# A change to a kernel

A Trainium2 kernel in raw Bass. Each change is traced through the code before it is run; then its result is given, and at the end why.

## The inputs

From the reference program:

~~~python
D_MODEL = 1024
BATCH = 1
SEQ = 512
DEPTH = 4
N_MIXERS = 3
N_NSA = (DEPTH + 2) // 3
N_SGU = (DEPTH + 1) // 3
N_POOL = DEPTH // 3
RMS_EPS = 1e-6
LN_EPS = 1e-5
NEG_INF = -1e30
FORCE_SCORE = 1e9
NSA_HEADS = 16
NSA_KV_GROUPS = 4
NSA_HPG = NSA_HEADS // NSA_KV_GROUPS
NSA_HEAD_DIM = D_MODEL // NSA_HEADS
CMP_BLOCK = 32
CMP_STRIDE = 16
CMP_HIDDEN = 4 * NSA_HEAD_DIM
SEL_BLOCK = 64
SEL_TOPN = 16
WINDOW = 512
NSA_QBLOCK = 64
NSA_IN = NSA_HEADS * NSA_HEAD_DIM + 6 * NSA_KV_GROUPS * NSA_HEAD_DIM + 3 * NSA_HEADS
ROPE_THETA = 500000.0
ROPE_DIM = NSA_HEAD_DIM // 4
SGU_GROUPS = 8
SGU_WIDTH = D_MODEL
SGU_GROUP_DIM = SGU_WIDTH // SGU_GROUPS
SGU_CHUNK = 128
POOL_WINDOWS = (2, 4, 8, 16)
POOL_GROUPS = len(POOL_WINDOWS)
POOL_WIDTH = D_MODEL
POOL_GROUP_DIM = POOL_WIDTH // POOL_GROUPS
FFN_HIDDEN = -(-8 * D_MODEL // (3 * 256)) * 256
kernel_name = 'hybrid_nsa_gmlp_pool_swiglu_trunk'
~~~

The reference program's inputs, by name, type and shape:

~~~text
x: float32 [1, 512, 1024]
positions: int32 [1, 512]
mix_norm: float32 [4, 1024]
ffn_norm: float32 [4, 1024]
final_norm: float32 [1024]
nsa_w_in: float32 [2, 1024, 2608]
nsa_cmp_pos_k: float32 [2, 32, 64]
nsa_cmp_k_w1: float32 [2, 2048, 256]
nsa_cmp_k_w2: float32 [2, 256, 64]
nsa_cmp_pos_v: float32 [2, 32, 64]
nsa_cmp_v_w1: float32 [2, 2048, 256]
nsa_cmp_v_w2: float32 [2, 256, 64]
nsa_w_out: float32 [2, 1024, 1024]
sgu_w_in: float32 [1, 1024, 2048]
sgu_ln_g: float32 [1, 1024]
sgu_ln_b: float32 [1, 1024]
sgu_w_s: float32 [1, 8, 128, 128]
sgu_b_s: float32 [1, 8, 128]
sgu_w_out: float32 [1, 1024, 1024]
pool_w_in: float32 [1, 1024, 1024]
pool_w_grp: float32 [1, 4, 256, 256]
pool_scale: float32 [1, 1024]
pool_w_out: float32 [1, 1024, 1024]
ffn_w_gate_up: float32 [4, 1024, 5632]
ffn_w_down: float32 [4, 2816, 1024]
~~~

## The kernel

This version passes the check below. Parts that the changes do not touch are left out, as marked.

~~~python
from contextlib import ExitStack
import numpy as np
import concourse.bass as bass
from concourse import mybir
F32 = mybir.dt.float32
F32R = mybir.dt.float32r
BF16 = mybir.dt.bfloat16
I32 = mybir.dt.int32
ALU = mybir.AluOpType
ACT = mybir.ActivationFunctionType
AX = mybir.AxisListType
P = 128
S = 512
D = 1024
MT = D // P
TT = S // P
HEADS, GROUPS, DH = 16, 4, 64
NCMP = 32
# ... lines 19 to 21 left out
RING = 4
RAW = 2
AHEAD = RING - 1
KCW = S + 16
POOL_PAD = 16
RMS_EPS, LN_EPS, NEG = 1e-6, 1e-5, -1e30
# ... lines 28 to 31 left out
(VC, KC, KS, KWIN, MIXED, GATE, W2, V, NSA_OUT) = (0, 2, 4, 6, 8, 24, 25, 26, 30)
# ... lines 33 to 37 left out
KEY_DMAS = 32
# ... lines 39 to 55 left out
PAR_COLS = _at
GATES = 3 * HEADS
CON = {"ident": 0, "causal": P, "tril": P + S, "cmask": 2 * P + S, "halves": 2 * P + S + TT * P,
       "end": 2 * P + S + TT * P + GATES}
CON_COLS = CON["end"]
class Plan:
    def __init__(self, mixers):
        self.mixers = mixers
        self.mix, self.ffn, self.nsa = [], [], []
        b = a = 0
        for kind, _ in mixers:
# ... lines 67 to 81 left out
        return sum(1 for c in self.plain if c < self.ffn[l])
    def plain_use(self, b):
        return sum(1 for c in self.plain if c <= b and c % RING == b % RING)
    def out_block(self, l):
        kind = self.mixers[l][0]
        return self.mix[l] + {"nsa": NSA_OUT, "sgu": SGU_OUT, "pool": POOL_OUT}[kind]
# ... lines 88 to 90 left out
    def norm_blocks(self, n):
        return self.out_block(n // 2) if n % 2 else self.part_block(n // 2 - 1, 2)[1]
ITEMS = GROUPS * TT
# ... lines 94 to 100 stand in the diff
        n = HEADS_PER_PACK[t_of(i)]
        out += [(i, 0, 1)] + [(i, r, n) for r in range(1, 9, n)]
# ... lines 103 to 123 stand in the diff
        return [(br, r // 2 + j) for j in range(2) for br in range(2)]
    return [((r + k - 1) // 4, (r + k - 1) % 4) for k in range(n)]
# ... lines 126 to 135 stand in the diff
    plan = Plan(mixers)
    ctx = ExitStack()
    with ctx:
        home = {}
        def sb(name, shape, dt):
            t = ctx.enter_context(nc.sbuf_tensor(name, shape, dt))
            home[name] = nc.sbuf_base - 4 * int(np.prod(shape[1:]))
            return t
        def over(name, shape, base, at, dt=F32):
            return nc.alloc_sbuf_tensor_at(name, shape, dt, offset=home[base] + 4 * at)
        def sem(name):
            return ctx.enter_context(nc.semaphore(name))
        x = sb("x", [P, MT, S], F32)
        xs_hi = sb("xs_hi", [P, MT, S], F32R)
        xs_lo = sb("xs_lo", [P, MT, S], F32R)
# ... lines 151 to 155 left out
        mix_hi = sb("mix_hi", [P, MT, S], F32R)
        mix_lo = sb("mix_lo", [P, MT, S], F32R)
# ... lines 158 to 160 left out
        vstat = sb("vstat", [P, S], F32)
        work = sb("work", [P, 2, S], F32)
        work2 = sb("work2", [P, 2, S], F32)
        rope = sb("rope", [P, 2, S], F32)
        vbd_all = sb("vbd_all", [P, GROUPS, 4, VW], F32)
        vcf = sb("vcf", [P, DH], F32)
# ... lines 167 to 172 stand in the diff
        causal_b = sb("causal_b", [P, S], BF16)
# ... lines 174 to 180 stand in the diff
        ncols = sb("ncols", [P, 2, 2 * TT], F32)
        lstd = sb("lstd", [P, 4, TT], F32)
        attn = over("attn", [P, MT, S], "xs_lo", 0)
        branch = over("branch", [P, 4, 4 * DH], "xs_hi", 4 * S)
# ... lines 185 to 188 left out
        xg = over("xg", [P, MT, S], "xs_hi", 0)
        bank = [ctx.enter_context(nc.psum_tensor(f"bank{i}", [P, S], F32)) for i in range(4)]
        pair = ctx.enter_context(nc.psum_tensor("bank45", [P, 2, S], F32))
# ... lines 192 to 201 stand in the diff
        key_lo = hid_lo[:, :, :].rearrange("p (r g) t -> p r g t", r=2)
        stage_hi, stage_lo = mix_hi[:, 0:4, :], mix_hi[:, 4:8, :]
        kc2 = big[:, :].rearrange("p (v g t) -> p v g t", v=2, g=GROUPS)
        qf = big[:, 0:MT * S].rearrange("p (m t) -> p m t", m=MT)
# ... lines 206 to 212 left out
        con = big[:, 0:CON_COLS]
# ... lines 214 to 218 left out
        def f32(ap):
            return ap.bitcast(F32)
# ... lines 221 to 235 left out
        block_done = sem("block_done")
# ... lines 237 to 246 left out
        con_ready, ones_ready, rope_step, rope_sin = (sem(n) for n in (
            "con_ready", "ones_ready", "rope_step", "rope_sin"))
        tab_ready = sem("tab_ready")
        rot_a, rot_b, rotated = sem("rot_a"), sem("rot_b"), sem("rotated")
        kc_rows, stage_hi_ready, stage_lo_ready, key_full = (sem(n) for n in (
            "kc_rows", "stage_hi_ready", "stage_lo_ready", "key_full"))
        kc_pad = sem("kc_pad")
        cm_full, ch_full, ch_turned, ch_ready = (sem(n) for n in (
            "cm_full", "ch_full", "ch_turned", "ch_ready"))
        kcmp_hi, vcmp_full = sem("kcmp_hi"), sem("vcmp_full")
        vbd_zero, vbd_ready, val_ones, val_done = (sem(n) for n in (
            "vbd_zero", "vbd_ready", "val_ones", "val_done"))
        gate_turned, gate_ready, gate_masked = sem("gate_turned"), sem("gate_ready"), sem("gate_masked")
# ... lines 260 to 266 stand in the diff
        v_gelu, ln_step, ln_var, ln_std, vn_ready, row_sums = (sem(n) for n in (
            "v_gelu", "ln_step", "ln_var", "ln_std", "vn_ready", "row_sums"))
        ws_masked, bias_ready, u_gelu, mixed, sv_ready, mix_full, mix_hi_ready, mix_lo_ready = (
            sem(n) for n in ("ws_masked", "bias_ready", "u_gelu", "mixed", "sv_ready", "mix_full",
                             "mix_hi_ready", "mix_lo_ready"))
        pool_step, d_full, d_hi, d_lo, grp_done, y_hi, y_lo, z_pad = (sem(n) for n in (
            "pool_step", "d_full", "d_hi", "d_lo", "grp_done", "y_hi", "y_lo", "z_pad"))
        last_square, most_squares, xg_ready, x_turned, y_act, y_dve = (sem(n) for n in (
            "last_square", "most_squares", "xg_ready", "x_turned", "y_act", "y_dve"))
# ... lines 276 to 285 stand in the diff
        def rows_to(n):
            return sum(1 for k in rows if k <= n)
        def cols_to(n):
            return sum(1 for k in range(n + 1) if k not in rows)
        rows = [n for n in range(plan.norms - 1) if n % 2 or mixers[n // 2][0] == "sgu"]
# ... lines 291 to 294 left out
        def wait_past(eng, sem_, value):
            if not (type(value) is int and value <= 0):
                eng.wait_ge(sem_, value)
# ... lines 298 to 310 left out
        block = ctx.enter_context(nc.Block())
        @block.sync
        def _(sp):
# ... lines 314 to 350 left out
        def _(gp):
# ... lines 352 to 364 left out
            def nsa(l, a):
                for c in range(8):
                    v, k0 = c // 4, 4 * (c % 4)
                    gp.wait_ge(kc_rows, 16 * a + 8 * (v + 1))
                    rows = bass.AP(tensor=big, offset=v * GROUPS * KCW + 2 * k0,
                                   ap=[[2 * GROUPS * KCW, P], [2, 4], [KCW, GROUPS], [16, NCMP]])
                    at = PAR["pos"] + 32 * plan.mixers[l][1] + 16 * v + k0
                    bias = bass.AP(tensor=par, offset=at, ap=[[PAR_COLS, P], [1, 4], [0, GROUPS], [0, NCMP]])
                    nc.gpsimd.tensor_tensor(cm[:, v, bass.ts(c % 4, S)].rearrange("p (k g n) -> p k g n", k=4, g=GROUPS),
                                            rows, bias, ALU.add).then_inc(cm_full, 1)
# ... lines 375 to 384 stand in the diff
                        nc.gpsimd.tensor_copy(vbd_all[NCMP * j:NCMP * (j + 1), g, j, 0:DH],
                                              vcf[NCMP * g:NCMP * (g + 1), :]).then_inc(vbd_ready, 1)
            def columns(n):
                k = cols_of.index(n) + 1
                gp.wait_ge(row_ready, n + 1)
                gp.dma_start(rows_at[k:k + 1, :], rrow[0:1, :]).then_inc(row_saved, 16)
                gp.wait_ge(row_saved, 16 * k)
                gp.dma_start(rcol[:, :, 0], rows_at[k, :].rearrange("(t p) -> p t", p=P),
# ... lines 393 to 406 stand in the diff
                gp.memset(vbd_all[NCMP * j:NCMP * (j + 1), :, j, DH:VW], 1.0).then_inc(vbd_zero, 1)
            gp.wait_ge(vbd_zero, 5)
# ... lines 409 to 419 left out
        def _(act):
# ... lines 421 to 449 left out
            def row(n):
# ... lines 451 to 502 left out
            def nsa(l, a):
# ... lines 504 to 563 left out
                nc.scalar.activation(vcf[:, :], bank[(B + W2) % RING][:, P:P + DH], ACT.Copy).then_inc(vcmp_full, 1)
                act.wait_ge(key_full, 16 * KEY_DMAS * (a + 1))
                for j in range(4):
                    if j == 3:
                        act.wait_ge(gate_turned, a + 1)
                        for t in range(TT):
# ... lines 570 to 579 stand in the diff
                nc.scalar.activation(rope[:, 1, :], work2[:, 0, :], ACT.Sin, scale=col("sign", 0)).then_inc(rope_sin, 1)
                nc.scalar.activation(rope[:, 0, :], tmp[:, 2, :], ACT.Sin).then_inc(rope_sin, 1)
            def queries_high(a, i):
                g, t = i // TT, t_of(i)
                for h in range(2):
# ... lines 585 to 611 stand in the diff
                    nc.scalar.activation(mix_hi[:, 2 * g:2 * g + 2, bass.ts(t, P)],
# ... lines 613 to 623 stand in the diff
                        out_high(i)
            def sgu(l):
                B, n = plan.mix[l], norm_of_mixer(l)
                for half in range(2):
# ... lines 628 to 640 left out
                    for t in range(TT):
                        src = bank[4 + t] if half else bank[(B + t) % RING]
# ... lines 643 to 696 left out
            nc.scalar.activation(ident[:, :], con[:, CON["ident"]:CON["ident"] + P], ACT.Copy).then_inc(con_ready, 1)
# ... lines 698 to 703 stand in the diff
                                 ).then_inc(con_ready, 1)
            nc.scalar.activation(cmask_b[:, :, :].rearrange("p a b -> p (a b)"),
                                 con[:, CON["cmask"]:CON["cmask"] + TT * P], ACT.Copy).then_inc(con_ready, 1)
            a = 0
            for l, (kind, _) in enumerate(plan.mixers):
                if kind == "nsa":
                    nsa(l, a)
                    a += 1
                elif kind == "sgu":
# ... lines 713 to 730 left out
        def _(dve):
# ... lines 732 to 896 left out
            def nsa(l, a):
# ... lines 898 to 969 left out
                nc.vector.tensor_tensor(kc[:, :, 1, :],
                                        bank[(B + W2) % RING][:, 0:P].rearrange("p (g n) -> p g n", g=GROUPS),
# ... lines 972 to 981 stand in the diff
                        dve.wait_ge(val_done, (TT - 1) * a + t + 1)
                    else:
                        dve.wait_ge(block_done, B + V + 4)
                    nc.vector.tensor_scalar(val[:, t, :, 0:DH],
                                            bank[4 + t][:, :].rearrange("p (b c) -> p b c", c=DH),
                                            rcol[:, t, 0:1], None, ALU.mult).then_inc(taken, 1)
                dve.wait_ge(gate_ready, 4 * (a + 1))
# ... lines 989 to 995 stand in the diff
                for h in range(2):
                    dve.wait_ge(q_hi_ready, 2 * (ITEMS * a + i) + h + 1)
                    nc.vector.scalar_tensor_tensor(
                        out=q_by_half[g][64 - 64 * h:128 - 64 * h, h, :, bass.ts(t, P)],
                        in0=qf[64 * h:64 * h + 64, 2 * g:2 * g + 2, bass.ts(t, P)], scalar=DH ** -0.5,
# ... lines 1001 to 1042 stand in the diff
                    dve.wait_ge(den_step, 4 * (i0 + i) + 2)
                    wait_past(dve, cs_added, i0 + i)
                    nc.vector.tensor_tensor(
                        branch[:, 0:2, :].rearrange("p c (j v) -> p c j v", v=DH), o[:, :, :, 0:DH],
                        d.unsqueeze(3).broadcast_to([P, 2, 4, DH]), ALU.mult).then_inc(cs_scaled, 1)
                def normalize_w(i):
# ... lines 1049 to 1055 stand in the diff
                    dve.wait_ge(den_step, 4 * (i0 + i) + 4)
                    wait_past(dve, osum_ready, i0 + i)
                    nc.vector.tensor_tensor(
                        branch[:, 2, :].rearrange("p (j v) -> p j v", v=DH), o[:, :, 0:DH],
                        d.unsqueeze(2).broadcast_to([P, 4, DH]), ALU.mult).then_inc(w_scaled, 1)
                def out_low(i):
                    g, t = i // TT, t_of(i)
                    tiles = (slice(None), slice(2 * g, 2 * g + 2), bass.ts(t, P))
                    dve.wait_ge(o_hi_ready, i0 + i + 1)
# ... lines 1065 to 1083 stand in the diff
                        out_low(i)
            def sgu(l):
# ... lines 1086 to 1254 left out
        def _(pe):
            def mm(out_, w, v, start, stop):
                return nc.tensor.matmul(out_, w, v, start=start, stop=stop)
# ... lines 1258 to 1375 left out
            def nsa(l, a):
# ... lines 1377 to 1383 left out
                def rows(k):
                    if k == 2:
                        norm_row(n)
# ... lines 1387 to 1392 left out
                for j in range(MIXED):
                    first = B + j == 0
# ... lines 1395 to 1439 left out
                last.then_inc(block_done, 1)
                def turn_gates():
                    pe.wait_ge(taken, B + V)
                    for t in range(TT):
# ... lines 1444 to 1468 stand in the diff
                            mm(dst[:, bass.ts(j, 2 * NCMP)], q_home[g][:, j, bass.ts(t, P)],
                               kc[:, g, :, :].rearrange("p c n -> p (c n)"), j == 0, False)
                        last = mm(dst[:, 0:2 * P].rearrange("p (j c n) -> p j c n", j=4, c=2)[:, :, 0, :], ident_b[:, :],
# ... lines 1472 to 1516 stand in the diff
                    wait_past(pe, o_lo_ready, i0 + i)
# ... lines 1518 to 1554 stand in the diff
                    out_part(2, 0, 2)
                    pe.wait_ge(o_lo_ready, i0 + ITEMS)
# ... lines 1557 to 1563 stand in the diff
                pe.wait_ge(var_ready, n + 1)
# ... lines 1565 to 1596 left out
            def pool(l):
                B = plan.mix[l]
                n0 = norm_of_mixer(l)
# ... lines 1600 to 1607 left out
                for n in range(MT):
                    m, dst = grouped(l, n)
# ... lines 1610 to 1639 left out
            def turn(k):
                h, t = turned[k]
                pe.wait_ge(xg_ready, 4 * (h + 1))
                if turned_in[k] < RING:
                    pe.wait_ge(taken, plan.blocks - (s_end - turned_in[k]) % RING)
                if turned_in[k] == 5:
                    pe.wait_ge(most_squares, 1)
                if turned_in[k] == 6:
                    pe.wait_ge(var_ready, n + 1)
                for m in range(4):
                    last = nc.tensor.transpose(bank[turned_in[k]][:, bass.ts(m, P)], xg[:, 4 * h + m, bass.ts(t, P)],
                                               ident[:, :])
                last.then_inc(x_turned, 1)
# ... lines 1653 to 1670 left out
    for l, (kind, j) in enumerate(mixers):
# ... lines 1672 to 1696 left out
        both = np.stack([gate, lin], axis=1)
# ... lines 1698 to 1733 left out
    con = np.zeros((P, CON_COLS), np.float32)
# ... lines 1735 to 1748 left out
    plan = Plan(mixers)
# ... lines 1750 to 1765 left out
~~~

## The check

Each version is built for the chip and then run in the instruction-level simulator with its race detector on. The run must end, and the outputs must be finite and agree with the reference within bounds. A version can fail by a data race, a semaphore race, a deadlock, NaN or inf, wrong values, a read of memory that it has not written, or a refusal by the build. The simulator fills memory that was never written with NaN and refuses most reads of bytes that still belong to an earlier tile. The race detector takes semaphore waits and drains, with what follows from them, as order. Queue order serves between TensorE's matmuls and transposes, except in the row-tile case below; on another engine it does not order a compute instruction's write after an earlier compute instruction's read, whatever the distance. It also counts as data races, when nothing orders them, two engines on one PSUM bank and 32-partition quadrant, reads included; two matmuls from different row tiles of one tiling mode into one bank and quadrant; and two Pool instructions in which different Q7 cores both read or both write the same 16 partitions, the cores being counted from each operand's start partition. A wait on an engine's compute instruction covers its earlier compute instructions. Most reads of SBUF or PSUM bytes last written under another tensor's name are refused, padding included.

## Change 1, to the kernel above

~~~diff
--- before.py
+++ after.py
@@ -94,7 +94,7 @@
 HEADS_PER_PACK = (4, 2, 1, 1)
 VW = DH + 1
 def t_of(i):
-    return TT - 1 - i % TT
+    return i if i < TT else TT - 1 - i % TT
 def packs_of_layer():
     out = []
     for i in range(ITEMS):
@@ -103,21 +103,38 @@
     return out
 PACKS = packs_of_layer()
 NPACKS = len(PACKS)
-FIRST = [next(p for p, k in enumerate(PACKS) if k[0] == i) for i in range(ITEMS)]
-LAST_S = [max(p for p, k in enumerate(PACKS) if k[0] == i and (k[1] <= 4 or not t_of(i))) for i in range(ITEMS)]
-LAST_IN = [max(p for p in range(NPACKS) if p % 2 == k) for k in range(2)]
-LAST_W = [max(p for p, k in enumerate(PACKS) if k[0] == i) for i in range(ITEMS)]
-UPTO = [sum(1 if PACKS[q][1] == 0 else PACKS[q][2] for q in range(p)) for p in range(NPACKS + 1)]
-TURN, MULT = 2, 3
-SCALE, SUM_T, OUT_T = MULT + 1, MULT + 3, MULT + 4
-Q_HI = 5
-STEPS = NPACKS + OUT_T + 1
-EARLY, LATE = 2, 4
-BY_DVE = [False for _ in PACKS]
-DVE_PACKS = sum(BY_DVE)
-ACT_PACKS = NPACKS - DVE_PACKS
-def rank(p):
-    return sum(1 for k in range(p + 1) if BY_DVE[k] == BY_DVE[p])
+def blocks_of_layer():
+    out = []
+    for i in range(ITEMS):
+        out += [(i, -1, 0)] + [(i, br, kb) for br in range(2) for kb in range(t_of(i) + 1)]
+    return out
+def turns_of_layer():
+    out = []
+    for i in range(ITEMS):
+        mine = [("pack", p) for p in range(NPACKS) if PACKS[p][0] == i]
+        out += mine[:2] + ([("rows", i - 1)] if i else []) + mine[2:]
+    return out + [("rows", ITEMS - 1)]
+def diagonal(b):
+    return BLOCKS[b][1] >= 0 and BLOCKS[b][2] == t_of(BLOCKS[b][0])
+BLOCKS = blocks_of_layer()
+NBLOCKS = len(BLOCKS)
+FIRST_B = [BLOCKS.index((i, -1, 0)) for i in range(ITEMS)]
+LAST_S = [BLOCKS.index((i, 0, t_of(i))) for i in range(ITEMS)]
+LAST_W = [BLOCKS.index((i, 1, t_of(i))) for i in range(ITEMS)]
+TURNS = turns_of_layer()
+HEAD = 4
+def step_of(k):
+    if k < HEAD:
+        return k // 2 - 2
+    return max((k - HEAD) // 2, (4 * (k - 13)) // 5)
+TURNS_AT = {s: [k for k in range(len(TURNS)) if step_of(k) == s] for s in range(-2, NBLOCKS + 1)}
+TURN_OF_PACK = [TURNS.index(("pack", p)) for p in range(NPACKS)]
+TURN_OF_ROWS = [TURNS.index(("rows", i)) for i in range(ITEMS)]
+LAG = 3
+SCALE, SUM_T, OUT_T = LAG + 1, LAG + 3, LAG + 4
+Q_HI = 4
+QUERIES_AT = [step_of(TURN_OF_PACK[next(p for p in range(NPACKS) if PACKS[p][0] == i)]) - Q_HI for i in range(ITEMS)]
+STEPS = NBLOCKS + OUT_T + 1
 def units(p):
     i, r, n = PACKS[p]
     if t_of(i) == 0:
@@ -126,10 +143,10 @@
 def pack_width(p):
     i, r, n = PACKS[p]
     return P if r == 0 else n * P * (t_of(i) + 1)
-def score_bank(l0, p):
-    return (l0 + p % 2) % RING
-def turn_bank(l0, p):
-    return (l0 + 2 + p % 2) % RING
+def score_bank(l0, k):
+    return (l0 + k % 2) % RING
+def turn_bank(l0, b):
+    return (l0 + 2 + b % 2) % RING
 def items_at(s, marks, lag):
     return [i for i in range(ITEMS) if marks[i] + lag == s]
 def build(nc, x_in, positions, stream, params, consts, b_s, out, mixers=MIXERS):
@@ -167,6 +184,7 @@
         par = sb("par", [P, PAR_COLS], F32)
         ident = sb("ident", [P, P], F32)
         tril = sb("tril", [P, P], BF16)
+        allowed = sb("allowed", [P, P], BF16)
         ones = sb("ones", [P, P], F32R)
         halves = sb("halves", [P, GATES], F32)
         ident_b = sb("ident_b", [P, P], BF16)
@@ -174,7 +192,8 @@
         cmask_b = sb("cmask_b", [P, TT, P], BF16)
         kc = sb("kc", [P, GROUPS, 2, NCMP], F32R)
         gates = sb("gates", [P, TT, 3, HEADS], F32)
-        nmax = sb("nmax", [P, 4, 4], F32)
+        nmax_c = sb("nmax_c", [P, 4], F32)
+        prob_c = sb("prob_c", [P, 4, P], F32)
         rden = sb("rden", [P, 3, 4], F32)
         bnst = sb("bnst", [P, TT, 2, 6], F32)
         mv = sb("mv", [P, TT, 2], F32)
@@ -192,10 +211,14 @@
         bank += [pair[:, 0, :], pair[:, 1, :]]
         bank += [ctx.enter_context(nc.psum_tensor(f"bank{i}", [P, S], F32)) for i in (6, 7)]
         tmp = tmp_all[:, 0:4 * S].rearrange("p (k t) -> p k t", k=4)
-        q_home = [mix_hi[:, 4:8, :], mix_hi[:, 4:8, :], xs_hi[:, 0:4, :], xs_hi[:, 0:4, :]]
+        q_home = [mix_hi[:, 4:8, :], mix_lo[:, 4:8, :], xs_hi[:, 0:4, :], xs_hi[:, 0:4, :]]
         q_by_half = [q.rearrange("p (jj h) t -> p h jj t", h=2) for q in q_home]
         val = tmp_all[:, :].rearrange("p (t b c) -> p t b c", t=TT, c=VW)
-        prob, pt = attn[:, 0:4, :], attn[:, 4:8, :]
+        pt = attn[:, 4:8, :]
+        qa = over("qa", [P, 3, S], "xs_lo", 0, F32R)
+        qa_by_half = qa[0:DH, :, :].rearrange("p s (jj h t) -> p s h jj t", jj=2, h=2)
+        nmax = over("nmax", [P, 2, 4, DH], "vstat", 0)
+        unused = over("unused", [P, 2, S], "xs_lo", 3 * S, BF16)
         osum = branch[:, 3, :]
         vbd = [vbd_all[:, g, :, :].rearrange("p j v -> p (j v)") for g in range(GROUPS)]
         key_hi = hid_hi[:, :, :].rearrange("p (r g) t -> p r g t", r=2)
@@ -260,7 +283,10 @@
         q_hi_ready, q_lo_ready = sem("q_hi_ready"), sem("q_lo_ready")
         score_ready, max_ready, cmax_ready, prob_ready = (sem(n) for n in (
             "score_ready", "max_ready", "cmax_ready", "prob_ready"))
-        prob_t, pt_act, pt_dve, pv_done = sem("prob_t"), sem("pt_act"), sem("pt_dve"), sem("pv_done")
+        key_pad, allowed_ready, nmax_zero, rows_turned, rows_ready, qa_ready = (sem(n) for n in (
+            "key_pad", "allowed_ready", "nmax_zero", "rows_turned", "rows_ready", "qa_ready"))
+        block_ready, pt_ready, pt_masked, pv_done = (sem(n) for n in (
+            "block_ready", "pt_ready", "pt_masked", "pv_done"))
         den_step, cs_scaled, w_scaled, cs_added, osum_ready = (sem(n) for n in (
             "den_step", "cs_scaled", "w_scaled", "cs_added", "osum_ready"))
         osum_t, o_hi_ready, o_lo_ready = sem("osum_t"), sem("o_hi_ready"), sem("o_lo_ready")
@@ -276,10 +302,12 @@
         s_end = (plan.blocks - 1) % RING
         turned = [(h, t) for h in range(2) for t in range(TT)]
         turned_in = [4, 7, (s_end + 1) % RING, (s_end + 2) % RING, (s_end + 3) % RING, s_end, 5, 6]
-        def wait_copied(eng, a, p):
-            if p >= 0:
-                eng.wait_ge(pt_dve if BY_DVE[p] else pt_act,
-                            a * (DVE_PACKS if BY_DVE[p] else ACT_PACKS) + rank(p))
+        def wait_turn(eng, a, k):
+            kind, n = TURNS[k]
+            if kind == "pack":
+                eng.wait_ge(max_ready, NPACKS * a + n + 1)
+            else:
+                eng.wait_ge(rows_ready, ITEMS * a + n + 1)
         rows_at = nc.dram_tensor("rows_at", (len(mixers), S), F32).ap()
         def norm_steps(n):
             return sum(3 if by_row(k) else 5 for k in range(n))
@@ -375,10 +403,20 @@
                 for j in range(KS, MIXED):
                     for stage, key, ready in ((stage_hi, key_hi, stage_hi_ready), (stage_lo, key_lo, stage_lo_ready)):
                         gp.wait_ge(ready, 4 * a + j - KS + 1)
+                        gp.wait_ge(block_done, plan.mix[l] + MIXED + 2 * (2 * (j - KS) + (stage is stage_lo)) - 2)
                         for half in range(2):
                             for h in range(2):
                                 gp.dma_start(key[64 * h:64 * h + 64, (j - KS) // 2, 2 * (j % 2) + half, :],
                                              stage[64 * half:64 * half + 64, j - KS, :]).then_inc(key_full, 16)
+                gp.wait_ge(key_full, 16 * KEY_DMAS * (a + 1))
+                gp.wait_ge(cm_full, 8 * (a + 1))
+                for row in range(2):
+                    for br in range(2):
+                        if row + br:
+                            gp.wait_ge(key_pad, 4 * a + 2 * row + br)
+                        gp.memset(f32(key_lo[DH + 32 * row:DH + 32 * row + 1, br, :, :].rearrange("p g t -> p (g t)")),
+                                  1.0 if row == br else 0.0).then_inc(key_pad, 1)
+                gp.wait_ge(key_pad, 4 * (a + 1))
                 gp.wait_ge(vcmp_full, a + 1)
                 for g in range(GROUPS):
                     for j in range(4):
@@ -393,14 +431,16 @@
                              allow_slow_non_contiguous=True).then_inc(rcol_full, 16)
                 gp.wait_ge(rcol_full, 16 * k)
             def attention(l, a):
-                for i in range(ITEMS):
-                    e = ITEMS * a + i
-                    gp.wait_ge(cs_scaled, e + 1)
-                    wait_past(gp, osum_t, e)
-                    nc.gpsimd.tensor_tensor(osum, branch[:, 0, :], branch[:, 1, :], ALU.add).then_inc(cs_added, 1)
-                    gp.wait_ge(w_scaled, e + 1)
-                    gp.wait_ge(cs_added, e + 1)
-                    nc.gpsimd.tensor_tensor(osum, osum, branch[:, 2, :], ALU.add).then_inc(osum_ready, 1)
+                i0 = ITEMS * a
+                for s in range(STEPS):
+                    for i in items_at(s, LAST_S, SCALE + 1):
+                        gp.wait_ge(cs_scaled, i0 + i + 1)
+                        wait_past(gp, osum_t, i0 + i)
+                        nc.gpsimd.tensor_tensor(osum, branch[:, 0, :], branch[:, 1, :], ALU.add).then_inc(cs_added, 1)
+                    for i in items_at(s, LAST_W, SCALE + 1):
+                        gp.wait_ge(w_scaled, i0 + i + 1)
+                        gp.wait_ge(cs_added, i0 + i + 1)
+                        nc.gpsimd.tensor_tensor(osum, osum, branch[:, 2, :], ALU.add).then_inc(osum_ready, 1)
             gp.memset(vbd_all[:, :, :, :].rearrange("p g j v -> p (g j v)"), 0.0).then_inc(vbd_zero, 1)
             gp.wait_ge(vbd_zero, 1)
             for j in range(4):
@@ -570,10 +610,10 @@
                             nc.scalar.activation(gates[:, t, :, :].rearrange("p a b -> p (a b)"),
                                                  bank[turn_bank(B + NSA_OUT, 0)][:, P * t:P * t + 3 * HEADS], ACT.Sigmoid,
                                                  scale=rcol[:, t, 0:1]).then_inc(gate_ready, 1)
-                        attention(l, a, 0, EARLY)
+                        attention(l, a, -2, -1)
                     split_after(B + V + j, (B + V + j) % RING)
                     queries_high(a, j)
-                attention(l, a, EARLY, STEPS)
+                attention(l, a, -1, STEPS)
                 out_projection(l)
             def sines():
                 act.wait_ge(rope_step, ROPE_STEPS)
@@ -585,27 +625,31 @@
                     nc.scalar.activation(q_by_half[g][64 * h:64 * h + 64, h, :, bass.ts(t, P)],
                                          qf[64 * h:64 * h + 64, 2 * g:2 * g + 2, bass.ts(t, P)],
                                          ACT.Copy, scale=DH ** -0.5).then_inc(q_hi_ready, 1)
+            def queries_again(a, i):
+                g, t = i // TT, t_of(i)
+                if i > 2:
+                    act.wait_ge(block_ready, NBLOCKS * a + LAST_W[i - 3] + 1)
+                for h in range(2):
+                    nc.scalar.activation(qa_by_half[:, i % 3, h, :, :],
+                                         qf[64 * h:64 * h + 64, 2 * g:2 * g + 2, bass.ts(t, P)],
+                                         ACT.Copy, scale=DH ** -0.5).then_inc(qa_ready, 1)
             def attention(l, a, lo, hi):
-                p0, i0, u0, l0 = NPACKS * a, ITEMS * a, UPTO[NPACKS] * a, plan.out_block(l)
-                def copy_pack(p):
-                    if not BY_DVE[p]:
-                        w = pack_width(p)
-                        act.wait_ge(prob_t, p0 + p + 1)
-                        wait_past(act, pv_done, p0 + p - 3)
-                        nc.scalar.activation(pt[:, p % 4, 0:w], bank[turn_bank(l0, p)][:, 0:w], ACT.Copy
-                                             ).then_inc(pt_act, 1)
+                p0, i0, n0, l0 = NPACKS * a, ITEMS * a, NBLOCKS * a, plan.out_block(l)
+                def rows(i):
+                    queries_again(a, i)
+                    act.wait_ge(rows_turned, i0 + i + 1)
+                    nc.scalar.activation(qa[DH:P, i % 3, :], bank[score_bank(l0, TURN_OF_ROWS[i])][0:DH, :], ACT.Copy
+                                         ).then_inc(rows_ready, 1)
+                def block(b):
+                    w = P if BLOCKS[b][1] < 0 else S
+                    act.wait_ge(block_ready, n0 + b + 1)
+                    wait_past(act, pv_done, n0 + b - 3)
+                    nc.scalar.activation(pt[:, b % 4, 0:w], bank[turn_bank(l0, b)][:, 0:w],
+                                         ACT.Copy if BLOCKS[b][1] < 0 else ACT.Exp).then_inc(pt_ready, 1)
                 def exponents(p):
-                    i, r, n = PACKS[p]
-                    if r == 0:
-                        act.wait_ge(max_ready, u0 + UPTO[p] + 1)
-                        nc.scalar.activation(prob[:, p % 4, 0:P], prob[:, p % 4, 0:P], ACT.Exp).then_inc(prob_ready, 1)
-                    else:
-                        w = P * (t_of(i) + 1)
-                        for j in range(n):
-                            sc = prob[:, p % 4, bass.ts(j, w)]
-                            act.wait_ge(max_ready, u0 + UPTO[p] + j + 1)
-                            nc.scalar.activation(sc, sc, ACT.Exp, bias=nmax[:, p % 4, j:j + 1], scale=-1.0
-                                                 ).then_inc(prob_ready, 1)
+                    i = PACKS[p][0]
+                    act.wait_ge(max_ready, p0 + p + 1)
+                    nc.scalar.activation(prob_c[:, i % 4, :], prob_c[:, i % 4, :], ACT.Exp).then_inc(prob_ready, 1)
                 def out_high(i):
                     g, t = i // TT, t_of(i)
                     act.wait_ge(osum_t, i0 + i + 1)
@@ -613,11 +657,17 @@
                                          bank[7][:, 0:2 * P].rearrange("p (m q) -> p m q", m=2), ACT.Copy
                                          ).then_inc(o_hi_ready, 1)
                 for s in range(lo, hi):
-                    if 0 <= s - TURN < NPACKS:
-                        copy_pack(s - TURN)
-                    if s < NPACKS:
-                        exponents(s)
-                    for i in items_at(s, FIRST, -Q_HI):
+                    for k in TURNS_AT.get(s, []):
+                        if TURNS[k][0] == "rows":
+                            rows(TURNS[k][1])
+                    if 0 <= s < NBLOCKS:
+                        block(s)
+                    for k in TURNS_AT.get(s - 1, []):
+                        if TURNS[k][0] == "pack" and PACKS[TURNS[k][1]][1] == 0:
+                            exponents(TURNS[k][1])
+                    for i in items_at(s, QUERIES_AT, 0):
+                        if i >= 3 * TT:
+                            act.wait_ge(block_ready, n0 + LAST_W[i - TT] + 1)
                         if i >= TT:
                             queries_high(a, i)
                     for i in items_at(s, LAST_W, OUT_T):
@@ -698,6 +748,8 @@
             nc.scalar.activation(halves[:, :], con[:, CON["halves"]:CON["halves"] + GATES], ACT.Copy
                                  ).then_inc(con_ready, 1)
             nc.scalar.activation(tril[:, :], con[:, CON["tril"]:CON["tril"] + P], ACT.Copy).then_inc(con_ready, 1)
+            nc.scalar.activation(allowed[:, :], con[:, CON["tril"]:CON["tril"] + P], ACT.Copy, scale=-NEG
+                                 ).then_inc(allowed_ready, 1)
             nc.scalar.activation(ident_b[:, :], con[:, CON["ident"]:CON["ident"] + P], ACT.Copy
                                  ).then_inc(con_ready, 1)
             nc.scalar.activation(causal_b[:, :], con[:, CON["causal"]:CON["causal"] + S], ACT.Copy
@@ -972,10 +1024,10 @@
                                         f32(kc[:, :, 0, :]), ALU.subtract).then_inc(taken, 1)
                 for j in range(4):
                     if j == 3:
-                        attention(l, a, 0, EARLY)
+                        attention(l, a, -2, -1)
                     split_after(B + V + j, (B + V + j) % RING)
                     queries_low(a, j)
-                attention(l, a, EARLY, LATE)
+                attention(l, a, -1, 0)
                 nc.vector.memset(val[:, :, :, DH:VW], 1.0).then_inc(val_ones, 1)
                 for t in range(TT):
                     if t < TT - 1:
@@ -989,7 +1041,7 @@
                 nc.vector.tensor_scalar(gates[:, 0, 0, :], gates[:, 0, 0, :], col("anyvalid", 0), None, ALU.mult
                                         ).then_inc(gate_masked, 1)
                 dve.wait_ge(gate_masked, a + 1)
-                attention(l, a, LATE, STEPS)
+                attention(l, a, 0, STEPS)
                 out_projection(l)
             def queries_low(a, i):
                 g, t = i // TT, t_of(i)
@@ -1001,42 +1053,48 @@
                         in1=f32(q_by_half[g][64 * h:64 * h + 64, h, :, bass.ts(t, P)]), op0=ALU.mult,
                         op1=ALU.subtract).then_inc(q_lo_ready, 1)
             def attention(l, a, lo, hi):
-                p0, i0, u0, l0 = NPACKS * a, ITEMS * a, UPTO[NPACKS] * a, plan.out_block(l)
+                p0, i0, n0, l0 = NPACKS * a, ITEMS * a, NBLOCKS * a, plan.out_block(l)
                 def maximum(p):
                     i, r, n = PACKS[p]
+                    src = bank[score_bank(l0, TURN_OF_PACK[p])]
                     dve.wait_ge(score_ready, p0 + p + 1)
                     if r == 0:
-                        parts = bank[score_bank(l0, p)][:, 0:2 * P].rearrange("p (j c n) -> p j c n", j=4, c=2)
-                        sc = prob[:, p % 4, 0:P].rearrange("p (j n) -> p j n", j=4)
-                        wait_past(dve, prob_t, p0 + p - 3)
+                        parts = src[:, 0:2 * P].rearrange("p (j c n) -> p j c n", j=4, c=2)
+                        sc = prob_c[:, i % 4, :].rearrange("p (j n) -> p j n", j=4)
+                        if i == 0:
+                            nc.vector.memset(nmax[:, :, :, :].rearrange("p s j c -> p (s j c)"), 0.0
+                                             ).then_inc(nmax_zero, 1)
+                        if i > 3:
+                            dve.wait_ge(block_ready, n0 + FIRST_B[i - 4] + 1)
                         nc.vector.tensor_reduce(sc, parts.rearrange("p j c n -> p j n c"), AX.X, ALU.add
                                                 ).then_inc(cmax_ready, 1)
                         dve.wait_ge(cmax_ready, 2 * (i0 + i) + 1)
-                        nc.vector.tensor_reduce(nmax[:, p % 4, :], sc, AX.X, ALU.max, negate=True
-                                                ).then_inc(cmax_ready, 1)
+                        nc.vector.tensor_reduce(nmax_c[:, :], sc, AX.X, ALU.max, negate=True).then_inc(cmax_ready, 1)
                         dve.wait_ge(cmax_ready, 2 * (i0 + i) + 2)
                         nc.vector.tensor_tensor(
-                            sc, sc, nmax[:, p % 4, :].unsqueeze(2).broadcast_to([P, 4, NCMP]), ALU.add
+                            sc, sc, nmax_c[:, :].unsqueeze(2).broadcast_to([P, 4, NCMP]), ALU.add
                         ).then_inc(max_ready, 1)
                     else:
                         w = P * (t_of(i) + 1)
-                        wait_past(dve, prob_t, p0 + p - 3)
-                        for j in range(n):
-                            nc.vector.tensor_tensor_reduce(
-                                out=prob[:, p % 4, bass.ts(j, w)], in0=bank[score_bank(l0, p)][:, bass.ts(j, w)],
-                                in1=causal_b[:, S - w:S], scale=-1.0, scalar=-NEG, op0=ALU.add, op1=ALU.min,
-                                accum_out=nmax[:, p % 4, j:j + 1]).then_inc(max_ready, 1)
-                def copy_pack(p):
-                    if BY_DVE[p]:
-                        w = pack_width(p)
-                        dve.wait_ge(prob_t, p0 + p + 1)
-                        wait_past(dve, pv_done, p0 + p - 3)
-                        nc.vector.tensor_copy(pt[:, p % 4, 0:w], bank[turn_bank(l0, p)][:, 0:w]).then_inc(pt_dve, 1)
+                        dve.wait_ge(nmax_zero, a + 1)
+                        dve.wait_ge(max_ready, p0 + p - 1)
+                        wait_past(dve, rows_turned, i0 + i - 1)
+                        for k, (br, j) in enumerate(units(p)):
+                            last = nc.vector.tensor_tensor_reduce(
+                                out=unused[:, p % 2, bass.ts(k, w)], in0=src[:, bass.ts(k, w)], in1=causal_b[:, S - w:S], scale=-1.0,
+                                scalar=-NEG, op0=ALU.add, op1=ALU.min, accum_out=nmax[:, i % 2, j, 32 * br:32 * br + 1])
+                        last.then_inc(max_ready, 1)
+                def cover(b):
+                    share = pt[:, b % 4, :].rearrange("p (j q) -> p j q", j=4)
+                    dve.wait_ge(allowed_ready, 1)
+                    dve.wait_ge(pt_ready, n0 + b + 1)
+                    nc.vector.tensor_tensor(share, share, allowed[:, :].unsqueeze(1).broadcast_to([P, 4, P]), ALU.min
+                                            ).then_inc(pt_masked, 1)
                 def normalize_cs(i):
                     g, t = i // TT, t_of(i)
                     d = rden[:, 0:2, :]
                     o = pair[:, :, 0:4 * VW].rearrange("p c (j v) -> p c j v", v=VW)
-                    dve.wait_ge(pv_done, p0 + LAST_S[i] + 1)
+                    dve.wait_ge(pv_done, n0 + LAST_S[i] + 1)
                     nc.vector.reciprocal(d, o[:, :, :, DH]).then_inc(den_step, 1)
                     dve.wait_ge(den_step, 4 * (i0 + i) + 1)
                     nc.vector.tensor_tensor(d, d, gates[:, t, 0:2, 4 * g:4 * g + 4], ALU.mult).then_inc(den_step, 1)
@@ -1049,7 +1107,7 @@
                     g, t = i // TT, t_of(i)
                     d = rden[:, 2, :]
                     o = bank[6][:, 0:4 * VW].rearrange("p (j v) -> p j v", v=VW)
-                    dve.wait_ge(pv_done, p0 + LAST_W[i] + 1)
+                    dve.wait_ge(pv_done, n0 + LAST_W[i] + 1)
                     nc.vector.reciprocal(d, o[:, :, DH]).then_inc(den_step, 1)
                     dve.wait_ge(den_step, 4 * (i0 + i) + 3)
                     nc.vector.tensor_tensor(d, d, gates[:, t, 2, 4 * g:4 * g + 4], ALU.mult).then_inc(den_step, 1)
@@ -1065,19 +1123,16 @@
                     nc.vector.tensor_tensor(mix_lo[tiles], bank[7][:, 0:2 * P].rearrange("p (m q) -> p m q", m=2),
                                             f32(mix_hi[tiles]), ALU.subtract).then_inc(o_lo_ready, 1)
                 for s in range(lo, hi):
-                    if s < NPACKS:
-                        maximum(s)
-                    if 0 <= s - TURN < NPACKS:
-                        copy_pack(s - TURN)
-                    for i in items_at(s, FIRST, 1 - Q_HI):
+                    for k in TURNS_AT.get(s, []):
+                        if TURNS[k][0] == "pack":
+                            maximum(TURNS[k][1])
+                    if 0 < s <= NBLOCKS and diagonal(s - 1):
+                        cover(s - 1)
+                    for i in items_at(s, QUERIES_AT, 0):
                         if i >= TT:
                             queries_low(a, i)
                     for i in items_at(s, LAST_S, SCALE):
-                        if t_of(i):
-                            normalize_cs(i)
-                    for i in items_at(s, LAST_S, SCALE - 1):
-                        if not t_of(i):
-                            normalize_cs(i)
+                        normalize_cs(i)
                     for i in items_at(s, LAST_W, SCALE):
                         normalize_w(i)
                     for i in items_at(s, LAST_W, OUT_T + 1):
@@ -1444,25 +1499,24 @@
                         last = mm(bank[turn_bank(B + NSA_OUT, 0)][:, P * t:P * t + GATES],
                                   work2[0:2 * GATES, 0, bass.ts(t, P)], halves[0:2 * GATES, :], True, True)
                     last.then_inc(gate_turned, 1)
-                steps, rest = attention(l, a)
+                turns, rest = attention(l, a)
                 def first_packs():
                     turn_gates()
                     pe.wait_ge(key_full, 16 * KEY_DMAS * (a + 1))
-                    steps(0, EARLY)
+                    pe.wait_ge(key_pad, 4 * (a + 1))
+                    turns(-2)
                 def next_packs():
                     pe.wait_ge(gate_ready, TT * (a + 1))
-                    steps(EARLY, LATE)
+                    turns(-1)
                 values(B + V, range(4, 8), {1: first_packs, 2: next_packs}, done=val_done)
                 rest()
                 out_projection(l, done=3)
             def attention(l, a):
-                p0, i0, u0, l0 = NPACKS * a, ITEMS * a, UPTO[NPACKS] * a, plan.out_block(l)
+                p0, i0, n0, l0 = NPACKS * a, ITEMS * a, NBLOCKS * a, plan.out_block(l)
                 def scores(p):
                     i, first, n = PACKS[p]
                     g, t = i // TT, t_of(i)
-                    dst = bank[score_bank(l0, p)]
-                    if p0 + p > 1:
-                        pe.wait_ge(max_ready, u0 + UPTO[p - 1] if p else u0 - PACKS[-1][2])
+                    dst = bank[score_bank(l0, TURN_OF_PACK[p])]
                     if first == 0:
                         pe.wait_ge(q_lo_ready, 2 * (i0 + i + 1))
                         for j in range(4):
@@ -1472,45 +1526,65 @@
                                   cmask_b[:, t, :].rearrange("p (j n) -> p j n", j=4), False, True)
                     elif t == 0:
                         for j in range(2):
-                            q = q_home[g][:, units(p)[2 * j][1], 0:P]
                             both = dst[:, bass.ts(j, 2 * P)].rearrange("p (b w) -> p b w", b=2)
-                            mm(both, q, key_hi[:, :, g, 0:P], True, False)
-                            last = mm(both, q, key_lo[:, :, g, 0:P], False, True)
+                            last = mm(both, q_home[g][:, units(p)[2 * j][1], 0:P], key_hi[:, :, g, 0:P], True, True)
                     else:
                         w = P * (t + 1)
                         for k, (br, j) in enumerate(units(p)):
-                            q = q_home[g][:, j, bass.ts(t, P)]
-                            mm(dst[:, bass.ts(k, w)], q, key_hi[:, br, g, 0:w], True, False)
-                            last = mm(dst[:, bass.ts(k, w)], q, key_lo[:, br, g, 0:w], False, True)
+                            last = mm(dst[:, bass.ts(k, w)], q_home[g][:, j, bass.ts(t, P)], key_hi[:, br, g, 0:w],
+                                      True, True)
                     last.then_inc(score_ready, 1)
-                def turn(p):
-                    wait_copied(pe, a, p - 2)
-                    chunks = pack_width(p) // P
-                    each = chunks if PACKS[p][1] == 0 else chunks // PACKS[p][2]
-                    for k in range(chunks):
-                        if k % each == 0:
-                            pe.wait_ge(prob_ready, u0 + UPTO[p] + k // each + 1)
-                        last = nc.tensor.transpose(bank[turn_bank(l0, p)][:, bass.ts(k, P)], prob[:, p % 4, bass.ts(k, P)],
-                                                   ident[:, :])
-                    last.then_inc(prob_t, 1)
-                def products(p):
-                    i, first, n = PACKS[p]
+                def turn_rows(i):
+                    pe.wait_ge(max_ready, p0 + max(p for p in range(NPACKS) if PACKS[p][0] == i) + 1)
+                    for j in range(4):
+                        last = nc.tensor.transpose(bank[score_bank(l0, TURN_OF_ROWS[i])][0:DH, bass.ts(j, P)],
+                                                   nmax[:, i % 2, j, :], ident[:, :])
+                    last.then_inc(rows_turned, 1)
+                def turns(s):
+                    for k in TURNS_AT.get(s, []):
+                        if k > 1:
+                            wait_turn(pe, a, k - 2)
+                        kind, n = TURNS[k]
+                        if kind == "pack":
+                            scores(n)
+                        else:
+                            turn_rows(n)
+                def block(b):
+                    i, br, kb = BLOCKS[b]
                     g, t = i // TT, t_of(i)
-                    wait_copied(pe, a, p)
-                    if first == 0:
+                    dst = bank[turn_bank(l0, b)]
+                    wait_past(pe, pt_ready, n0 + b - 1)
+                    if br < 0:
+                        pe.wait_ge(prob_ready, i0 + i + 1)
+                        last = nc.tensor.transpose(dst[:, 0:P], prob_c[:, i % 4, :], ident[:, :])
+                    else:
+                        if br == 0 and kb == 0:
+                            pe.wait_ge(qa_ready, 2 * (i0 + i + 1))
+                            pe.wait_ge(rows_ready, i0 + i + 1)
+                        mm(dst[:, :].rearrange("p (j q) -> p j q", j=4), key_hi[:, br, g, bass.ts(kb, P)],
+                           q_home[g][:, :, bass.ts(t, P)], True, False)
+                        last = mm(dst[:, :], key_lo[:, br, g, bass.ts(kb, P)], qa[:, i % 3, :], False, True)
+                    last.then_inc(block_ready, 1)
+                def products(b):
+                    i, br, kb = BLOCKS[b]
+                    g, t = i // TT, t_of(i)
+                    if diagonal(b):
+                        pe.wait_ge(pt_masked, 2 * (i0 + i) + br + 1)
+                    else:
+                        pe.wait_ge(pt_ready, n0 + b + 1)
+                    if br < 0:
                         if i == 0:
                             pe.wait_ge(taken, plan.mix[l] + NSA_OUT)
                             pe.wait_ge(val_ones, a + 1)
                             pe.wait_ge(vbd_ready, 16 * (a + 1))
                         wait_past(pe, cs_scaled, i0 + i)
-                        last = mm(bank[4][:, 0:4 * VW], pt[:, p % 4, 0:P], vbd[g], True, True)
+                        last = mm(bank[4][:, 0:4 * VW], pt[:, b % 4, 0:P], vbd[g], True, True)
                     else:
-                        if first == (5 if t else 1):
+                        if br == 1 and kb == 0:
                             wait_past(pe, w_scaled, i0 + i)
-                        for k, (br, j) in enumerate(units(p)):
-                            for kb in range(t + 1):
-                                last = mm(bank[5 + br][:, bass.ts(j, VW)], pt[:, p % 4, bass.ts(k * (t + 1) + kb, P)],
-                                          val[:, kb, g + GROUPS * br, :], kb == 0, kb == t)
+                        for j in range(4):
+                            last = mm(bank[5 + br][:, bass.ts(j, VW)], pt[:, b % 4, bass.ts(j, P)],
+                                      val[:, kb, g + GROUPS * br, :], kb == 0 and j == 0, kb == t and j == 3)
                     last.then_inc(pv_done, 1)
                 def turn_out(i):
                     pe.wait_ge(osum_ready, i0 + i + 1)
@@ -1518,37 +1592,31 @@
                     for m in range(2):
                         last = nc.tensor.transpose(bank[7][:, bass.ts(m, P)], osum[:, bass.ts(m, P)], ident[:, :])
                     last.then_inc(osum_t, 1)
-                def steps(lo, hi):
-                    for s in range(lo, hi):
-                        if s < NPACKS:
-                            scores(s)
-                        if 0 <= s - TURN < NPACKS:
-                            turn(s - TURN)
                 def out_part(k, lo, hi):
                     b = l0 + k
                     if lo == 0:
                         pe.wait_ge(w_lo_ready, b + 1)
                         if k < 2:
-                            pe.wait_ge(max_ready, u0 + UPTO[LAST_IN[k] + 1])
+                            wait_turn(pe, a, max(n for n in range(len(TURNS)) if n % 2 == k))
                         else:
-                            wait_copied(pe, a, LAST_IN[k % 2])
+                            pe.wait_ge(pt_ready, n0 + NBLOCKS - (NBLOCKS - 1 - k) % 2)
                         pe.wait_ge(o_lo_ready, i0 + ITEMS - TT)
                     for m in range(lo, hi):
                         last = mm3(bank[b % RING][:, :], wslot(b % RING, m * P), mix(m), m == 0, m == MT - 1)
                     if hi == MT:
                         last.then_inc(block_done, 1)
                 def rest():
-                    for s in range(LATE, NPACKS + SUM_T):
-                        steps(s, s + 1)
-                        if s == LATE:
-                            products(LATE - 1 - MULT)
-                        if 0 <= s - MULT < NPACKS:
-                            products(s - MULT)
+                    for s in range(NBLOCKS + SUM_T):
+                        turns(s)
+                        if s < NBLOCKS:
+                            block(s)
+                        if 0 <= s - LAG < NBLOCKS:
+                            products(s - LAG)
                         for i in items_at(s, LAST_W, SUM_T):
                             if i < ITEMS - 1:
                                 turn_out(i)
-                        if NPACKS <= s + 1 < NPACKS + MULT:
-                            k = s + 1 - NPACKS
+                        if NBLOCKS <= s + 1 < NBLOCKS + LAG:
+                            k = s + 1 - NBLOCKS
                             out_part(0, 2 * k, 2 * k + 2)
                     out_part(1, 0, MT - 2)
                     turn_out(ITEMS - 1)
@@ -1557,7 +1625,7 @@
                     out_part(0, MT - 2, MT)
                     out_part(1, MT - 2, MT)
                     out_part(2, 2, MT)
-                return steps, rest
+                return turns, rest
             def sgu(l):
                 B, n = plan.mix[l], norm_of_mixer(l)
                 values(B, [(B + t) % RING for t in range(TT)], {1: lambda: norm(n)}, MT * n)
~~~

### Trace

1. Hunks in order.
- `t_of` runs 0,1,2,3 for items 0..3. Tables BLOCKS, TURNS, `step_of` and QUERIES_AT are new. `score_bank` and `turn_bank` are indexed by turn and by block.
- New SBUF: `allowed`, `nmax_c`, `prob_c`. New overlays: `qa` and `unused` on xs_lo, `nmax` on vstat. `q_home[1]` moves to mix_lo[4:8].
- Semaphores `key_pad`, `allowed_ready`, `nmax_zero`, `rows_turned`, `rows_ready`, `qa_ready`, `block_ready`, `pt_ready`, `pt_masked`; `wait_turn`.
- Pool: `block_done` waits before key DMAs, four memsets of key_lo rows, `attention` by steps.
- ACT: `queries_again`, `rows`, `block`, `exponents`, a build of `allowed`. DVE: `maximum`, `cover`. PE: `turn_rows`, `turns`, `block`, `products`, `out_part`, `rest`.

2. Tables. Packs per t are 3,5,9,9, so NPACKS=104 and TURNS=120. Blocks per item are 3,5,7,9, so NBLOCKS=96. FIRST_B = 0,3,8,15,24,33,40,45,48,57,64,69,72,81,88,93. Rows turns sit at k=5,11,21,31,41,51,57,61,71,...,101,111,117,119. The last step is max(57,84)=84, inside the table.

3. Does rows(i) come before its first score block on ACT and PE? PE waits `rows_ready, i0 + i + 1` at block FIRST_B+1. Steps of rows: 0,3,8,14,22,30,35,38,46,54,59,62,70,78,83,84. Blocks needing them: 1,4,9,16,25,34,41,46,49,58,65,70,73,82,89,94. Every one is in time, with ACT issuing `rows` ahead of `block(s)`.

4. Compressed exponents run at turn step+1, after ACT `block(s)`. Item 0 runs at -1, before block 0; item 1 at 0 against block 3; item 2 at 3 against 8. No cycle.

5. Ring of `qa[i % 3]`: rows(7) at step 38 waits LAST_W[4]=32; rows(11) at 62 waits 56; rows(15) at 84 waits 80. All are already issued by PE. `prob_c[i % 4]` is reused after `block_ready, n0 + FIRST_B[i - 4] + 1`; item 4 at step 12 needs block 0. For `nmax_c`, a same-engine rewrite follows a wait on `cmax_ready` of the next reduce, which is later than the old reader.

6. Arithmetic of the scores. q_home holds hi in one half and lo in the other; key_hi is in both halves. key_lo rows 0..63 meet `qa` rows 0..63 (hi). Row 64 is 1.0 for br 0 and row 96 is 1.0 for br 1 (`1.0 if row == br`). `turn_rows` puts column 0 on partition 0 and column 32 on partition 32, and ACT copies them to 64 and 96. Do the other key_lo rows 65..95 leak in? They meet zero columns of `nmax`, zeroed by the memset guarded by `nmax_zero`. The maximum uses key_hi only, but the same shift enters numerator and denominator and cancels. The dropped lo·lo term is tiny.

7. `nmax` slots: item i waits `rows_turned, i0 + i - 1`, so item i-2 has been transposed. `unused[p % 2]` is rewritten after `max_ready, p0 + p - 1`, which is pack p-2 complete. Only the last unit increments `max_ready`; it covers its pack's earlier units. Writers of vstat in earlier phases are left out.

8. xs_lo overlays: qa is 0..3S, unused 3S..4S (2·512 bf16 is S words), pt from 4S. Could DVE or ACT overwrite xs_lo while the V blocks read it? `maximum(1)` writes m tile 3 after first_packs. The body of `values` is left out. The removed code wrote prob slots 0,1 at that hook and pt slots 0,1 (m 4,5) after next_packs, which fits hooks placed after V blocks 1 and 2, leaving m 0..3 and then 0..5 free. The new pt writes wait for `block_ready`, issued only in `rest` after every V block, which is later than before. qa at m 0..2 is written after ACT has waited `max_ready` of pack 0.

9. Score banks: turn k waits turn k-2 through `wait_turn`, on `max_ready` for a pack or `rows_ready` for rows, the reader in each case. Turn banks: `wait_past(pe, pt_ready, n0 + b - 1)` means b-2 has been read. The gate bank l0+2 is released by `gate_ready` before `rest`. PE and a reader never meet on a bank.

10. `pt[b % 4]`: ACT waits `pv_done, n0 + b - 3`, so b-4 is consumed. Diagonal blocks are two per item; `2 * (i0 + i) + br + 1` matches one `pt_masked` each. DVE covers b at step b+1 and PE uses it at b+3. An unmasked large exponent is clipped by `ALU.min` with 0 or 1e30. `allowed` must be 1e30 where key ≤ query with keys on partitions; the constant's orientation under "tril" is in left-out lines. SGU's mask use is also unseen, so this stays open.

11. Products: `kb == 0 and j == 0` starts the bank once. The Trainium skill on PSUM says `first_mm` clears the bits of the whole 2 KiB bank over the quadrants and later matmuls overwrite where the bit is clear, so j=1..3 overwrite on kb=0 and add afterwards. The old per-j start would have wiped sums under kb-outer order; this one does not. Banks 4/5 wait `cs_scaled`, bank 6 waits `w_scaled`.

12. Queries: g=1 in mix_lo[4:8] is read until item 7. `out_low` writes that region first for item 8, after its PV products. g=3 reuses xs_hi[0:4]: item 12 at step 56 waits LAST_W[8]=56, after ACT `block(56)`; item 13 at 64 needs 63; 14 at 72 needs 68; 15 at 77 needs 71. No deadlock.

13. Normalisation: cs at LAST_S+4 and w at LAST_W+4 alternate, so `den_step` counts 4i+1..4 hold. For a t=0 item at F, the next item's product is at step F+6 and needs DVE step F+5. `turn_out(i)` waits `o_lo_ready` of i-1, reached at LAST_W[i-1]+8, while the turn is at least LAST_W[i-1]+9.

14. Tail: `out_part(0)` at s=95 waits turn 118, `out_part(1)` turn 119, and `out_part(2)` pt_ready 95, which covers block 94, the last on that bank. STEPS=104 covers out_low at 103.

15. Pool: memset starts 64 and 96 are legal, and they are chained by `key_pad`, by `cm_full` before and `key_pad` after, so cores stay ordered; PE waits `key_pad, 4 * (a + 1)`. The `block_done` thresholds reach MIXED-2+14=20, below GATE=24, and PE waits for keys only in first_packs. The F32 memset of an F32R tensor goes through `f32`. A builder rule on it is not shown.

16. Space: growth is 256+16+2048-64 = 2256 bytes. The total cannot be formed.

17. Weighing: no certain fault on the printed lines. The riskiest new access is the xs_lo overlay during the V blocks, closed for pt by `block_ready` and for qa by `max_ready`. The orientation of `allowed` and vstat's free time rest on unseen lines. The forecast is a pass.

Verdict before the run: it passes the check (chance of passing: 75 in 100).

### Result

The version passed the check. It also gave the right result on a Trainium2 chip.

## Why change 1 passed

A near version failed with a data race:

~~~text
RaceCondition: Single-core race (core 0)
READ(tril) without proper synchronization with prior op WRITE(tril) which is Activation instruction #30, but this READ is only synchronized with Activation instructions through #10.
Prior Instruction I-919 : ACT Activation out=[dt.bfloat16@tril_set:[[128, 128], [1, 128]]] in=[dt.float32@big_set+640:[[4224, 128], [1, 128]], 0, 1, 0] func=ActivationFunctionType.Copy  update:S[con_ready]++1
Current Instruction I-923 : ACT Activation out=[dt.bfloat16@allowed_set:[[128, 128], [1, 128]]] in=[dt.bfloat16@tril_set:[[128, 128], [1, 128]], 0, 1000000000000000000000000000000, 0] func=ActivationFunctionType.Copy  update:S[allowed_ready]++1
~~~

From that version to this one (the hunks that bear on the fault; 8 others are left out):

~~~diff
--- before.py
+++ after.py
@@ -749,4 +749,6 @@
                                  ).then_inc(con_ready, 1)
             nc.scalar.activation(tril[:, :], con[:, CON["tril"]:CON["tril"] + P], ACT.Copy).then_inc(con_ready, 1)
+            nc.scalar.activation(allowed[:, :], con[:, CON["tril"]:CON["tril"] + P], ACT.Copy, scale=-NEG
+                                 ).then_inc(allowed_ready, 1)
             nc.scalar.activation(ident_b[:, :], con[:, CON["ident"]:CON["ident"] + P], ACT.Copy
                                  ).then_inc(con_ready, 1)
@@ -755,5 +757,4 @@
             nc.scalar.activation(cmask_b[:, :, :].rearrange("p a b -> p (a b)"),
                                  con[:, CON["cmask"]:CON["cmask"] + TT * P], ACT.Copy).then_inc(con_ready, 1)
-            nc.scalar.activation(allowed[:, :], tril[:, :], ACT.Copy, scale=1e30).then_inc(allowed_ready, 1)
             a = 0
             for l, (kind, _) in enumerate(plan.mixers):
@@ -1077,12 +1078,14 @@
                         w = P * (t_of(i) + 1)
                         dve.wait_ge(nmax_zero, a + 1)
+                        dve.wait_ge(max_ready, p0 + p - 1)
                         wait_past(dve, rows_turned, i0 + i - 1)
                         for k, (br, j) in enumerate(units(p)):
                             last = nc.vector.tensor_tensor_reduce(
-                                out=unused[:, 0:w], in0=src[:, bass.ts(k, w)], in1=causal_b[:, S - w:S], scale=-1.0,
+                                out=unused[:, p % 2, bass.ts(k, w)], in0=src[:, bass.ts(k, w)], in1=causal_b[:, S - w:S], scale=-1.0,
                                 scalar=-NEG, op0=ALU.add, op1=ALU.min, accum_out=nmax[:, i % 2, j, 32 * br:32 * br + 1])
                         last.then_inc(max_ready, 1)
                 def cover(b):
                     share = pt[:, b % 4, :].rearrange("p (j q) -> p j q", j=4)
+                    dve.wait_ge(allowed_ready, 1)
                     dve.wait_ge(pt_ready, n0 + b + 1)
                     nc.vector.tensor_tensor(share, share, allowed[:, :].unsqueeze(1).broadcast_to([P, 4, P]), ALU.min
~~~

The place where the near version broke is the new constant `allowed`. It is built once on ACT, beside `tril`, from the same data. The near version built it with `nc.scalar.activation(allowed[:, :], tril[:, :], ACT.Copy, scale=1e30)`, a read of bytes that an earlier ACT instruction had just written, with no wait between.

The message names exactly that pair. I-919 writes `tril` as Activation instruction #30. I-923 reads it and is synchronized only through #10. The deciding rule comes from the check's text and the message: waits and drains give order, and queue order on ACT does not.

This version reads `con[:, CON["tril"]:CON["tril"] + P]` with `scale=-NEG`. The source is therefore `big`, as for its printed neighbours, and no read of `tril` remains in the build of `allowed`. The wait that covers `con` itself is in left-out lines.

The consumer is closed too: `cover` now has `dve.wait_ge(allowed_ready, 1)` before the `ALU.min`. The near run stopped at its first race, so it does not show what omitting that wait would do (not run).

The same near diff adds `dve.wait_ge(max_ready, p0 + p - 1)` and alternates `unused[:, p % 2, ...]`. A pack's dead output thus lands only on bytes whose writer among the packs, pack p-2 or an earlier one, has finished.

The trace in hindsight. The forecast was right. The ring and bank counts of steps 2 to 5, 9 and 12 to 14 recount correctly and carry the pass. The risk that the near run shows was not examined: step 10 asks only about the orientation of `allowed`, not its source or `allowed_ready`. Step 6 is incomplete: "key_lo rows 65..95" leaves out 97..127, which also meet zero columns of `nmax`. Step 8 rests on a guess about hooks in the left-out `values`. The removed code wrote only tiles 0 and 1 at the first hook, while `unused` now writes tile 3 there. The result settles this for the tested run, along with the free time of vstat, the mask orientation and the F32 memset.

To carry over. When a change derives a new constant on chip, check whether its source was just written by the same engine without a wait, and whether every consumer on another engine waits for the new constant.
